# A change to a kernel

A Trainium2 kernel in raw Bass. Each change is traced through the code before it is run; then its result is given, and at the end why.

## The inputs

From the reference program:

~~~python
D_MODEL = 1024
BATCH = 1
SEQ = 256
DEPTH = 1
HEAD_DIM = 64
FOX_HEADS = 8
NSA_HEADS = 8
NSA_GROUPS = 2
NSA_HPG = NSA_HEADS // NSA_GROUPS
BRANCH_WIDTH = 512
N_BRANCH = 2
N_NSA_BRANCH = 3
ROPE_DIM = HEAD_DIM // 4
ROPE_THETA = 500000.0
Q_BLOCK = 128
CMP_LEN = 32
CMP_STRIDE = 16
CMP_HIDDEN = 2 * HEAD_DIM
SLC_LEN = 64
SLC_TOP = 16
WINDOW = 512
FORGET_BIAS_INIT = 4.0
FORCED_SCORE = 1e9
NEG_INF = -1e30
PEER_HEADS = 8
N_KEYS = 128
N_EXPERTS = N_KEYS * N_KEYS
PEER_QDIM = 256
PEER_TOPK = 16
PEER_CHUNK = 128
RMS_EPS = 1e-6
KV_WIDTH = NSA_GROUPS * HEAD_DIM
IN_SPLITS = (BRANCH_WIDTH, BRANCH_WIDTH, BRANCH_WIDTH, FOX_HEADS, BRANCH_WIDTH,
             KV_WIDTH, KV_WIDTH, KV_WIDTH, KV_WIDTH, KV_WIDTH, KV_WIDTH,
             NSA_HEADS * N_NSA_BRANCH, N_BRANCH * D_MODEL)
D_IN = sum(IN_SPLITS)
DELTA_HEAD_DIM = 128
DELTA_WIDTH = D_MODEL // 2
N_DELTA_HEADS = DELTA_WIDTH // DELTA_HEAD_DIM
SHORT_CONV = 5
CHUNK = 64
POOL_WINDOWS = (2, 4, 8, 16)
def setup_inputs(seed=0):
    out = dict(first_inputs(seed))
    for name, value in second_inputs(seed + 1).items():
        if name != "x":
            out[name + "_2"] = value
    return out
def setup_inputs(seed=0):
    import zlib
    import numpy as np
    out = dict(_drawn_inputs(seed))
    spreads = {}
    factors = {'norm_mix': 4.918,
     'fox_f_bias': 16.986,
     'nsa_cmp_pos': 7.747,
     'norm_ffn': 17.191,
     'norm_mix_w_2': 3.113,
     'head_norm_w_2': 5.809,
     'pool_scale_2': 4.03,
     'norm_ffn_w_2': 4.252,
     'norm_final_w_2': 8.081}
    for name, (base, spread) in spreads.items():
        noise = np.random.default_rng([zlib.crc32(name.encode()), seed]).standard_normal(out[name].shape)
        drawn = base * np.exp(spread * noise) if base else spread * noise
        out[name] = __import__('jax').numpy.asarray(drawn.astype(out[name].dtype))
    for name, factor in factors.items():
        out[name] = (out[name] * factor).astype(out[name].dtype)
    return out
~~~

## The kernel

This version passes the check below. Parts that the changes do not touch are left out, as marked.

~~~python
import concourse.bass as bass
from concourse import mybir
from contextlib import ExitStack
F32 = mybir.dt.float32
F32R = mybir.dt.float32r
U32 = mybir.dt.uint32
ALU = mybir.AluOpType
ACT = mybir.ActivationFunctionType
AX = mybir.AxisListType
P = 128
D = 1024
KB = D // P
S = 256
NT = S // P
HW = 1024
PW = 2048
# ... lines 17 to 21 left out
NKEYS = 128
NEXP, CAP = 16, 32
# ... lines 24 to 30 stand in the diff
    def __call__(self, ins):
        self.n += 1
        ins.then_inc(self.sem, 1)
        self.eng.wait_ge(self.sem, self.n)
class Carve:
    def __init__(self, tile):
        self.tile, self.at = tile, 0
    def __call__(self, *shape):
# ... lines 39 to 43 left out
        names = "abcd"[:len(shape)]
        if len(shape) > 1:
# ... lines 46 to 56 stand in the diff
        sync.dma_start(self.piece(g), src).then_inc(self.loaded[g % self.slots], 16)
    def arrived(self, eng, g, turn=0):
        eng.wait_ge(self.loaded[g % self.slots], 16 * (g // self.slots + 1) + 16 * turn)
def build_kernel(nc, A, out):
    ctx = ExitStack()
    with ctx:
        def sb(stack, name, shape, dt=F32):
            return stack.enter_context(nc.sbuf_tensor(name, shape, dt))
# ... lines 65 to 67 left out
        def sem(name):
            stage_sems.append(nc.alloc_semaphore(name))
            return stage_sems[-1]
# ... lines 71 to 76 left out
        h = sb(ctx, "h", [P, NT, D])
        gains = sb(ctx, "gains", [P, 4, KB])
        ss = sb(ctx, "ss", [P, 4])
# ... lines 80 to 86 stand in the diff
        chain_act, chain_dve = lasting_sem("chain_act"), lasting_sem("chain_dve")
        links = {}
# ... lines 89 to 94 left out
        T.nc, T.A, T.ctx, T.sb, T.sem, T.link, T.ps = nc, A, ctx, sb, sem, link, ps
# ... lines 96 to 101 stand in the diff
        T.stream1 = stream1
        def stream2(g):
            return A["stream2"][g]
        T.stream2 = stream2
        x_loaded = sem("x_loaded")
        with nc.Block() as block:
            @block.sync
            def _(sync):
# ... lines 110 to 116 stand in the diff
                act.dma_start(ident[:, :], A["ident"]).then_inc(consts_loaded, 16)
                act.wait_ge(consts_loaded, 32)
                act.wait_ge(x_loaded, 16)
        T.hT_stack = ExitStack()
        T.hT = sb(T.hT_stack, "hT", [P, KB, S])
        T.split_stack = ExitStack()
        split_tiles(T, T.split_stack, "first")
        mixer1(T)
        merge_and_peer(T)
        first.close()
        next_block()
        T.hT = sb(ctx, "hT2", [P, KB, S])
        second_block(T)
def split_tiles(T, stack, name):
# ... lines 131 to 137 stand in the diff
    bank_ready, bank_free = sem(f"{name}_bank_ready"), sem(f"{name}_bank_free")
# ... lines 139 to 145 stand in the diff
        xs = T.sb(stack, f"{name}_xs", [P, NT, D])
    def pieces_of(eng, body):
        done = 0
        for mode, pieces, dst, func in groups:
            loops = (pieces - 1) // 4 if per == 2 and pieces >= 8 else 0
# ... lines 151 to 157 left out
    def raw(u):
# ... lines 159 to 162 left out
    with nc.Block() as block:
        @block.sync
        def _(sync):
            refill(sync)
        @block.scalar
        def _(act):
            for t in range(NT):
                nc.scalar.activation(xs[:, t, :], h[:, t, :], ACT.Square, accum_out=ss[:, t:t + 1]).then_inc(squares_done, 1)
# ... lines 171 to 177 stand in the diff
            if n_split:
                split_high(0, 0)
                split_high(1, 0)
            for b in range(TB):
                act.wait_ge(bank_ready, b + 1)
                for kk in range(2):
                    k = 2 * b + kk
                    nc.scalar.activation(hT[:, k, :], ps[:, b, kk * S:(kk + 1) * S], ACT.Copy,
                                         scale=T.gains[:, gain, k:k + 1]).then_inc(bank_free, 1)
                if n_split:
                    act.wait_ge(bank_free, 2 * (b + 1))
                    nc.scalar.activation(T.parts[:, 0, 2 * b:2 * b + 2, :], hT[:, 2 * b:2 * b + 2, :], ACT.Copy).then_inc(h_high, 1)
            def body(group, p, n, i):
# ... lines 191 to 196 left out
                else:
# ... lines 198 to 203 stand in the diff
            dve.wait_ge(squares_done, NT)
            nc.vector.tensor_scalar(ss[:, 2:4], ss[:, 0:2], 1.0 / D, EPS, ALU.mult, ALU.add).then_inc(mean_done, 1)
            dve.wait_ge(root_done, 1)
            link(nc.vector.reciprocal(ss[:, 2:4], ss[:, 2:4]))
            for t in range(NT):
                nc.vector.tensor_scalar(xs[:, t, :], h[:, t, :], ss[:, 2 + t:3 + t], None, ALU.mult).then_inc(scaled, 1)
            def split_low(u, i):
                dve.wait_ge(w_high, i * 8 + (u + 1))
                high, low = parts_of(u)
                nc.vector.tensor_tensor(low, raw(u), high.bitcast(F32), ALU.subtract).then_inc(w_low, 1)
            if n_split:
                split_low(0, 0)
                split_low(1, 0)
                for b in range(TB):
                    dve.wait_ge(h_high, b + 1)
                    two = slice(2 * b, 2 * b + 2)
                    nc.vector.tensor_tensor(T.parts[:, 1, two, :], hT[:, two, :], T.parts[:, 0, two, :].bitcast(F32),
                                            ALU.subtract).then_inc(h_low, 1)
# ... lines 222 to 227 left out
        def _(pe):
# ... lines 229 to 239 left out
            def body(group, p, n, i):
                mode, bank = group[0], n % 4
                pe.wait_ge(bank_free, i * 4 + (KB + n - 3))
                for half in range(2):
                    g = g0 + (2 * n + half if per == 2 else n)
                    if mode == "F":
# ... lines 246 to 248 left out
                        for k in range(KB):
                            for m, (w, x) in enumerate(((wh, 0), (wl, 0), (wh, 1))):
                                last = nc.tensor.matmul(ps[:, bank, half * S:(half + 1) * S], w[:, k, :], T.parts[:, x, k, :],
                                                        start=(k == 0 and m == 0), stop=(k == KB - 1 and m == 2))
                                if k == 0 and m == 0 and (per == 2 or half == 1):
                                    last.then_inc(ring.used, 1)
# ... lines 255 to 261 stand in the diff
                            for k in range(KB):
                                last = nc.tensor.matmul(ps[:, bank, at:at + P], hT[:, k, t * P:(t + 1) * P], w[:, k, :],
                                                        start=(k == 0), stop=(k == KB - 1))
                        last.then_inc(ring.used, 1)
                    else:
                        if half == 0:
                            ring.arrived(pe, g)
                        w = ring.piece(g).rearrange("p (k c) -> p k c", k=KB)
# ... lines 270 to 272 left out
                        if half == 1:
                            last.then_inc(ring.used, 1)
            pieces_of(pe, body)
            small(pe, small_done)
# ... lines 277 to 283 stand in the diff
EARLY_GATES = 6
G_ATT = G_GATE[EARLY_GATES]
def mixer1(T):
    nc, A, ps, sem = T.nc, T.A, T.ps, T.sem
    stack = ExitStack()
    sb = lambda name, shape: T.sb(stack, name, shape)
    h, hT, ident, ring = T.h, T.hT, T.ident, T.ring1
# ... lines 291 to 307 left out
    def refill(sync):
# ... lines 309 to 313 left out
    def small(pe, done):
# ... lines 315 to 317 left out
        for t in range(NT):
            for k in range(KB):
# ... lines 320 to 329 stand in the diff
    ones_row = carve(S)
# ... lines 331 to 336 left out
    vcmp = sb("vcmp", [16, 2, DH])
# ... lines 338 to 355 stand in the diff
        pe.wait_ge(gate_low, u + 1)
        wh, wl = gate_parts(u)
        for k in range(KB):
            for m, (w, x) in enumerate(((wh, 0), (wl, 0), (wh, 1))):
                last = nc.tensor.matmul(ps[:, 7, (u % 2) * S:(u % 2 + 1) * S], w[:, k, :], T.parts[:, x, k, :],
                                        start=(k == 0 and m == 0), stop=(k == KB - 1 and m == 2))
                if k == 0 and m == 0:
                    last.then_inc(ring.used, 1)
        last.then_inc(gate_done, 1)
    def gate_keep(act, pair):
        act.wait_ge(gate_done, 2 * pair + 2)
        at = MERGE + 2 * pair
        nc.scalar.activation(proj[:, at:at + 2, :].rearrange("p b s -> p (b s)"), ps[:, 7, :], ACT.Copy).then_inc(gate_kept, 1)
    with nc.Block() as block:
        @block.sync
        def _(sync):
            for g in range(G_MIXED + RING1, G_ATT + RING1):
# ... lines 373 to 379 stand in the diff
            def rotate(j):
                b = NQ + 2 * j
                if j >= 2:
                    pe.wait_ge(rot_used, j - 1)
                nc.tensor.matmul(ps[:, j % 2, :], rot[:, :], proj[:, b:b + 2, :].rearrange("p b s -> p (b s)"),
                                 start=True, stop=True).then_inc(rot_done, 1)
            def compress(i):
                j, lh = i // 4, i % 4
                ring.arrived(pe, G_CMP[i])
                w1 = ring.piece(G_CMP[i]).rearrange("p (l c) -> p l c", l=8)
# ... lines 390 to 394 left out
                                                stop=(lh == 3 and ll >= 6), tile_position=(lo, at))
# ... lines 396 to 416 stand in the diff
                pe.wait_ge(hsum_ready, j + 1)
                for grp in range(2):
                    for par in range(2):
                        at = 64 * grp + 32 * par
# ... lines 421 to 427 stand in the diff
                                 start=True, stop=True)
            for grp in range(2):
# ... lines 430 to 450 stand in the diff
            gate_split_high(act, 3)
# ... lines 452 to 466 stand in the diff
            nc.vector.memset(kb[:, :, :, NCMP:], 0.0).then_inc(kb_ready, 1)
# ... lines 468 to 507 left out
FOX, CMP, SLC, WIN = range(4)
def attention(T, stack, proj, vtok, gates, clog, kcmp, vcmp, causal, mask_cmp, sel8,
              gate_split_high, gate_split_low, gate_unit, gate_keep):
    nc, A, ps, sem = T.nc, T.A, T.ps, T.sem
    ring = T.ring1
# ... lines 513 to 530 left out
    late = {3 * p + i: EARLY_GATES + 2 * p + i for p in range(5) for i in range(2)}
    with nc.Block() as block:
        @block.sync
        def _(sync):
            for g in range(G_ATT + RING1, G_BRANCH + RING1):
# ... lines 536 to 542 stand in the diff
            def gate(n):
                if n in late:
                    gate_unit(pe, late[n])
# ... lines 546 to 579 left out
            def values(n):
# ... lines 581 to 583 left out
                first = kind in (FOX, CMP)
                done = sum(1 for u in units[:n] if u[2] in (FOX, WIN))
# ... lines 586 to 635 left out
        def _(act):
# ... lines 637 to 644 left out
            def evacuate(n):
# ... lines 646 to 651 left out
                nc.scalar.activation(pT[0:rows, n % 2, :, 0:blocks, :], src, ACT.Copy).then_inc(pt_sb, 1)
            def output(n):
                t, hg, kind = units[n]
                if kind in (FOX, WIN):
                    act.wait_ge(values_done, n + 1)
                    nc.scalar.activation(yT[:, kind == WIN, 2 * hg:2 * hg + 2, t * P:(t + 1) * P],
                                         ps[:, 6, 0:2 * P].rearrange("p (a s) -> p a s", a=2), ACT.Copy).then_inc(out_sb, 1)
            def gate(n):
# ... lines 660 to 662 left out
                u = EARLY_GATES + 2 * p + 2
                if n % 3 == 1 and u < 16:
                    gate_split_high(act, u)
                if n % 3 == 2:
# ... lines 667 to 672 stand in the diff
def merge_and_peer(T):
    nc, A, ps, sem, ring = T.nc, T.A, T.ps, T.sem, T.ring1
    h, hT, ident = T.h, T.hT, T.ident
    arena, yT, proj = T.arena, T.yT, T.proj
    stack = ExitStack()
    UNITS = NT * HEADS
    PICKS = UNITS * TOPK
# ... lines 680 to 694 left out
    assert carve.at <= 6 * 2 * D
    xs = sc[:, 1, :, :].rearrange("p (t k) c -> p t (k c)", t=NT)
    block16 = lambda i: arena[:, 2 * D * i:2 * D * (i + 1)]
# ... lines 698 to 704 stand in the diff
    spare = T.sb(stack, "peer_slot", [P, 2 * D])
    slot_of = [block16(i) for i in range(6, 12)] + [spare[:, :]]
    AT_ONCE = len(slot_of)
    slot_of += [block16(12), block16(14), block16(15)]
    AFTER_OUT = len(slot_of)
# ... lines 710 to 716 stand in the diff
    uses, turn, before = {}, [], []
    for n in range(PICKS):
        past = uses.setdefault(place_of(n), [])
# ... lines 720 to 731 stand in the diff
        "peer_dot", "peer_gelu", "peer_coef", "peer_diag", "peer_slot_free", "peer_res"))
# ... lines 733 to 735 left out
    landed = [sem(f"peer_landed{i}") for i in range(len(slot_of))]
    xrow = lambda t: ps[:, 2 * t:2 * t + 2, :].rearrange("p b d -> p (b d)")
    tok = lambda t: slice(t * P, (t + 1) * P)
    SPREAD = range(HEADS - 3)
# ... lines 740 to 760 stand in the diff
                pool.wait_ge(idx_ready, u + 1)
                for k in range(TOPK):
                    n = u * TOPK + k
                    if before[n] is not None:
# ... lines 765 to 767 left out
                    elif place_of(n) >= AFTER_OUT:
# ... lines 769 to 775 stand in the diff
        @block.tensor
        def _(pe):
            for c in range(4):
                if c >= 2:
                    pe.wait_ge(up_used, 2 * (c - 1))
                for half in range(2):
                    g = G_BRANCH + 2 * c + half
                    ring.arrived(pe, g)
                    w = ring.piece(g).rearrange("p (k c) -> p k c", k=KB)
                    for n in range(2):
                        for k in range(4):
                            last = nc.tensor.matmul(ps[:, 2 * (c % 2) + n, half * S:(half + 1) * S], w[:, 4 * n + k, :],
# ... lines 788 to 807 stand in the diff
            def transposes(t):
                for b in range(2):
                    pe.wait_ge(scaled, 2 * t + b + 1)
                    for k in range(4):
                        last = nc.tensor.transpose(ps[:, 2 * t + b, k * P:(k + 1) * P], xs[:, t, (4 * b + k) * P:(4 * b + k + 1) * P],
# ... lines 813 to 828 left out
            def queries(u):
# ... lines 830 to 834 left out
                for k in range(KB):
                    for m, (w, x) in enumerate(((wh, 0), (wl, 0), (wh, 1))):
# ... lines 837 to 843 stand in the diff
                pe.wait_ge(sc_sb, hd)
# ... lines 845 to 850 left out
            def picks(j):
                for n in range(G * j, G * j + G):
                    t, first, last_pick = n // (PICKS // NT), n % (PICKS // NT) == 0, (n + 1) % (PICKS // NT) == 0
# ... lines 854 to 861 left out
            pe.wait_ge(wq_loaded, 32)
# ... lines 863 to 887 left out
        def _(act):
            for c in range(4):
                for n in range(2):
                    nc.scalar.activation(gate_of(c, n), gate_of(c, n), ACT.Sigmoid).then_inc(gate_open, 1)
            nc.scalar.activation(ssq[:, 12:13], ident[:, 0:1], ACT.Sqrt)
            def squares(t, b):
                act.wait_ge(res_done, 2 * t + b + 1)
# ... lines 895 to 905 left out
            def first_keep_queries(t):
                act.wait_ge(q0_ps, t + 1)
                nc.scalar.activation(qT[:, 0, :, tok(t)], ps[:, 2 + 4 * t:4 + 4 * t, 0:P], ACT.Copy).then_inc(q_sb, 1)
            def first_keep_scores(t):
                act.wait_ge(sc_ps, t + 1)
                nc.scalar.activation(sc[:, t, 0:2, :], ps[:, (7, 2)[t], 0:2 * NKEYS].rearrange("p (c k) -> p c k", c=2),
                                     ACT.Copy).then_inc(sc_sb, 1)
            def parts_high(t):
                act.wait_ge(h_act, 4 * (t + 1))
# ... lines 915 to 921 stand in the diff
            def keep_queries(hd):
                act.wait_ge(unit_done, 2 * hd)
                nc.scalar.activation(qT[:, hd % 4, :, :].rearrange("p c s -> p (c s)"), ps[:, 6 + hd % 2, :], ACT.Copy).then_inc(q_sb, 1)
            def keep_scores(hd):
                act.wait_ge(sc_ps, hd + 2)
                nc.scalar.activation(sc[:, :, 2 * hd:2 * hd + 2, :], ps[:, 2 + hd % 2, :].rearrange("p (t c k) -> p t c k", t=NT, c=2),
                                     ACT.Copy).then_inc(sc_sb, 1)
# ... lines 929 to 979 left out
        def _(dve):
            link = T.link(dve, "dve", T.chain_dve)
            for c in range(4):
                dve.wait_ge(gate_open, 2 * (c + 1))
                dve.wait_ge(ring.used, G_BRANCH + 2 * (c + 1))
                if c >= 2:
                    dve.wait_ge(merge_ready, c - 1)
                for n in range(2):
                    nc.vector.tensor_tensor(mt[:, c % 2, n, :], ps[:, 2 * (c % 2) + n, :], gate_of(c, n), ALU.mult).then_inc(up_used, 1)
                dve.wait_ge(up_used, 2 * (c + 1))
# ... lines 990 to 999 stand in the diff
                dve.wait_ge(squares_done, 2 * t + 1)
                link(nc.vector.tensor_scalar(ssq[:, 4 + t:5 + t], ssq[:, 2 * t:2 * t + 1], 1.0 / D, EPS, ALU.mult, ALU.add))
                dve.wait_ge(squares_done, 2 * t + 2)
                nc.vector.scalar_tensor_tensor(ssq[:, 6 + t:7 + t], ssq[:, 2 * t + 1:2 * t + 2], 1.0 / D, ssq[:, 4 + t:5 + t],
                                               ALU.mult, ALU.add).then_inc(mean_done, 1)
            def scale(t):
                dve.wait_ge(root_done, t + 1)
                link(nc.vector.reciprocal(ssq[:, 10 + t:11 + t], ssq[:, 8 + t:9 + t]))
                for b in range(2):
                    cols = slice(b * BANK, (b + 1) * BANK)
                    nc.vector.tensor_scalar(xs[:, t, cols], h[:, t, cols], ssq[:, 10 + t:11 + t], None, ALU.mult).then_inc(scaled, 1)
# ... lines 1011 to 1015 left out
            def parts_low(t):
                dve.wait_ge(h_high, t + 1)
                nc.vector.tensor_tensor(T.parts[:, 1, :, tok(t)], hT[:, :, tok(t)], T.parts[:, 0, :, tok(t)].bitcast(F32),
                                        ALU.subtract).then_inc(h_low, 1)
            def split_low(u):
                dve.wait_ge(w_high, u - 1)
                high, low = parts_of(u)
                nc.vector.tensor_tensor(low, raw(u), high.bitcast(F32), ALU.subtract).then_inc(w_low, 1)
# ... lines 1024 to 1052 left out
            def places(u):
# ... lines 1054 to 1136 left out
def norm_tokens(T, name, sync_extra):
    nc, A, ps, sem, h, ss = T.nc, T.A, T.ps, T.sem, T.h, T.ss
    stack = ExitStack()
    gain = T.sb(stack, f"{name}_gain", [P, D])
# ... lines 1141 to 1143 left out
    with nc.Block() as block:
        @block.sync
        def _(sync):
            sync.dma_start(gain[:, :], A[name]).then_inc(gain_loaded, 16)
            sync_extra(sync)
        @block.scalar
        def _(act):
            for t in range(NT):
                nc.scalar.activation(junk[:, :], h[:, t, :], ACT.Square, accum_out=ss[:, t:t + 1]).then_inc(squares, 1)
                act.wait_ge(squares, t + 1)
            act.wait_ge(mean, 1)
            nc.scalar.activation(ss[:, 2:4], ss[:, 2:4], ACT.Sqrt).then_inc(root, 1)
        @block.vector
        def _(dve):
            link = T.link(dve, "dve", T.chain_dve)
            dve.wait_ge(squares, NT)
            nc.vector.tensor_scalar(ss[:, 2:4], ss[:, 0:2], 1.0 / D, EPS, ALU.mult, ALU.add).then_inc(mean, 1)
            dve.wait_ge(root, 1)
            link(nc.vector.reciprocal(ss[:, 2:4], ss[:, 2:4]))
            dve.wait_ge(gain_loaded, 16)
            for t in range(NT):
                nc.vector.scalar_tensor_tensor(h[:, t, :], h[:, t, :], ss[:, 2 + t:3 + t], gain[:, :], ALU.mult,
                                               ALU.mult).then_inc(normed, 1)
    stack.close()
class ExpertRing:
    def __init__(self, arena, loaded, used):
        self.buf = arena[:, 0:RING3 * PW].rearrange("p (n c) -> p n c", n=RING3)
        self.loaded, self.used = loaded, used
    def piece(self, i):
        place = i % RING3
        if place < RING2:
            place = (place + G2_EXP) % RING2
        return self.buf[:, place, :]
    def arrived(self, eng, i, pair=0):
        eng.wait_ge(self.loaded[i % RING3], 16 * (i // RING3 + 1) + pair * (16 * PAIR // RING3))
# ... lines 1179 to 1181 left out
PER = 3 * KB
PAIR = 2 * PER
LEVELS = 6
# ... lines 1185 to 1191 stand in the diff
        for g in range(RING2):
            ring.issue(sync, g, A["stream2"][g])
    norm_tokens(T, "norm_final", start_ring)
    stack = ExitStack()
    sb = lambda name, *shape: T.sb(stack, name, [P, *shape])
    high_c = Carve(high)
# ... lines 1198 to 1202 left out
    xs = more(NT, D)
# ... lines 1204 to 1223 left out
    c2 = sem("second_consts")
    def refill(sync):
# ... lines 1226 to 1229 left out
    def small(pe, done):
# ... lines 1231 to 1242 left out
    T.low = T.sb(stack, "low", [P, 4 * PW])
# ... lines 1244 to 1380 left out
    nc, A, ps, sem = T.nc, T.A, T.ps, T.sem
    h, ident, ring = T.h, T.ident, T.ring2
# ... lines 1383 to 1439 left out
        def _(pool):
            pool.wait_ge(eg_ready, 4)
            for d in range(2):
                for t in range(NT):
                    col = 63 if d == 0 else 0
                    ends = eg[:, :, d, t, :].rearrange("p c (h s) -> p c h s", h=DHEADS)[:, :, :, col]
                    last = nc.gpsimd.tensor_copy(egl[:, t, d, :, :], ends)
            last.then_inc(egl_ready, 1)
            for b in range(4):
                rows = eg[:, :, b % 2, b // 2, :].rearrange("p c (h s) -> p h c s", h=DHEADS)
                cols = slice((b // 2) * P, (b // 2 + 1) * P)
                nc.gpsimd.tensor_tensor(grp(qdec, b).rearrange("p h (c s) -> p h c s", c=2),
                                        qkT[:, 0, :, cols].rearrange("p h (c s) -> p h c s", c=2), rows, ALU.mult)
        @block.scalar
        def _(act):
            for d in range(2):
                act.wait_ge(d2_in, d + 1)
                nc.scalar.activation(side(qkm, d), side(qkm, d), ACT.Exp).then_inc(d2_ready, 1)
            for n in range(4):
                d, ch = n // 2, n % 2
                act.wait_ge(row_ps, 2 + n + 1)
                nc.scalar.activation(eg[:, ch, d, :, :].rearrange("p t s -> p (t s)"), ps[:, 2 * ch + d, :], ACT.Exp).then_inc(eg_ready, 1)
            act.wait_ge(scal_sb, 1)
            nc.scalar.activation(scal[:, 2, :], scal[:, 2, :], ACT.Exp).then_inc(scal_exp, 1)
            nc.scalar.activation(scal[:, 4, :], scal[:, 0, :], ACT.Exp).then_inc(scal_exp, 1)
# ... lines 1465 to 1498 left out
        def _(pool):
            for n in range(STEPS):
                lev, b = n // 4, n % 4
                if n >= 2:
                    pool.wait_ge(p_ps, n - 1)
                if 2 <= n < 6:
                    pool.wait_ge(x_done, xs_after(n - 2))
                nc.gpsimd.tensor_tensor(alt(n), own(at, b), masks[:, b % 2, lev, :].unsqueeze(1).broadcast_to([P, 4, CH]),
                                        ALU.mult).then_inc(alt_ready, 1)
                if 12 <= n < 16:
                    g = n - 12
                    nc.gpsimd.tensor_tensor(grp(kdec, g), tok2[:, 0, g // 2, :, :],
                                            scal[:, 2, 4 * g:4 * g + 4].unsqueeze(2).broadcast_to([P, 4, P]), ALU.mult)
# ... lines 1512 to 1550 left out
        def _(act):
            for n in range(4, STEPS):
                act.wait_ge(p_ps, n + 1)
                if n >= 6:
                    act.wait_ge(xx_ps, n - 5)
                nc.scalar.activation(pb(n), bank_own(n % 2), ACT.Copy).then_inc(p_sb, 1)
# ... lines 1557 to 1695 left out
        def _(act):
            for b in range(4):
                act.wait_ge(wu_ps, 2 * b + 1)
                both = ps[:, 3 * (b % 2):3 * (b % 2) + 2, 0:DHEADS * CH].rearrange("p a (h c) -> p h a c", h=DHEADS)
                nc.scalar.activation(grp(wT, b).rearrange("p h (a c) -> p h a c", a=2), both, ACT.Copy).then_inc(w_sb, 1)
            for n, (st, d) in enumerate(steps):
                c, u0, cols, t, half = place(st, d)
                act.wait_ge(o_ps, n + 1)
                nc.scalar.activation(od[:, d, :, c * CH:(c + 1) * CH], ps[:, 4 + d, 0:S].rearrange("p (h s) -> p h s", h=4),
                                     ACT.Copy).then_inc(o_sb, 1)
            act.wait_ge(on_ms, 1)
            nc.scalar.activation(orn[:, :], orn[:, :], ACT.Sqrt).then_inc(on_rt, 1)
# ... lines 1708 to 1710 left out
        def _(sync):
            for i in range(RING2):
                sync.wait_ge(ring.used, G2_EXP - RING2 + i + 1)
                sync.dma_start(T.expert_ring.piece(i), A["experts_in"][0, i // KB, i % KB]).then_inc(T.expert_ring.loaded[i], 16)
        @block.tensor
        def _(pe):
            for c in range(4):
                ring.arrived(pe, G2_OUT + c)
                w = ring.piece(G2_OUT + c).rearrange("p (k c) -> p k c", k=KB)
                for t in range(NT):
                    for k in range(KB):
                        last = nc.tensor.matmul(ps[:, c, t * S:(t + 1) * S], oT[:, k, t * P:(t + 1) * P], w[:, k, :],
                                                start=(k == 0), stop=(k == KB - 1))
                last.then_inc(ring.used, 1)
        @block.vector
        def _(dve):
            for c in range(4):
                dve.wait_ge(ring.used, G2_OUT + c + 1)
                x = h[:, :, 256 * c:256 * (c + 1)]
                nc.vector.tensor_tensor(x, x, ps[:, c, :].rearrange("p (t c) -> p t c", t=NT), ALU.add).then_inc(res2, 1)
    stack.close()
    experts(T)
def experts(T):
    nc, A, ps, sem = T.nc, T.A, T.ps, T.sem
    h, hT, ident, ring = T.h, T.hT, T.ident, T.expert_ring
# ... lines 1736 to 1738 left out
    xs = low_c(NT, D)
# ... lines 1740 to 1746 left out
    sb = lambda name, *shape: T.sb(stack, name, [P, *shape])
# ... lines 1748 to 1757 left out
    c3 = sem("expert_consts")
    def refill(sync):
# ... lines 1760 to 1763 left out
    def small(pe, done):
# ... lines 1765 to 1808 left out
        def _(act):
            act.wait_ge(ex_sub, 1)
            nc.scalar.activation(probs[:, :, :], probs[:, :, :], ACT.Exp).then_inc(ex_exp, 1)
            nc.scalar.activation(xs_parts[:, 0, :, :], xs[:, :, :], ACT.Copy).then_inc(xs_high, 1)
            for k in range(KB):
                act.wait_ge(xg_ps, k + 1)
                nc.scalar.activation(xg[:, k, :], ps[:, k % 4, :], ACT.Copy, scale=T.gains[:, 3, k:k + 1]).then_inc(xg_sb, 1)
        @block.gpsimd
        def _(pool):
            pool.wait_ge(xs_high, 1)
            nc.gpsimd.tensor_tensor(xs_parts[:, 1, :, :], xs[:, :, :], xs_parts[:, 0, :, :].bitcast(F32), ALU.subtract).then_inc(xs_low, 1)
# ... lines 1820 to 1843 left out
    o_normed, out_ps = [sem(f"fin_normed{t}") for t in range(NT)], sem("fin_out_ps")
    used = lambda n, e: e * PER + n
# ... lines 1846 to 1964 left out
        def _(pool):
            pool.wait_ge(o_gain, 16)
            for half in range(2):
                cols_h = slice(half * BANK, (half + 1) * BANK)
                pool.wait_ge(h_ready, 2 * half + 2)
                nc.gpsimd.tensor_tensor(gained[:, cols_h], h[:, 1, cols_h], gain_f[:, cols_h], ALU.mult).then_inc(o_gained, 1)
    stack.close()
    expert_stack.close()
def host_arrays(inputs):
# ... lines 1974 to 2008 left out
    small = np.zeros((KB, P, 160), f32)
# ... lines 2010 to 2104 left out
~~~

## The check

Each version is built for the chip and then run in the instruction-level simulator with its race detector on. The run must end, and the outputs must be finite and agree with the reference within bounds. A version can fail by a data race, a semaphore race, a deadlock, NaN or inf, wrong values, a read of memory that it has not written, or a refusal by the build. The simulator fills memory that was never written with NaN and refuses most reads of bytes that still belong to an earlier tile.

## Change 1, to the kernel above

~~~diff
--- before.py
+++ after.py
@@ -24,7 +24,7 @@
 EPS = 1e-6
 NEG = -1e30
 SCALE = DH ** -0.5
-RING1, RING2, RING3 = 4, 8, 16
+RING1, RING2, RING3 = 8, 8, 16
 class Link:
     def __init__(self, eng, sem, n=0):
         self.eng, self.sem, self.n = eng, sem, n
@@ -46,11 +46,10 @@
             part = part.rearrange(f"p ({' '.join(names)}) -> p {' '.join(names)}", **dict(zip(names, shape)))
         return part
 class Ring:
-    def __init__(self, buf, slots, loaded, used):
-        self.buf, self.slots, self.loaded, self.used = buf, slots, loaded, used
-        self.issued = 0
+    def __init__(self, places, loaded, used):
+        self.places, self.slots, self.loaded, self.used = places, len(places), loaded, used
     def piece(self, g):
-        return self.buf[:, g % self.slots, :]
+        return self.places[g % self.slots]
     def issue(self, sync, g, src, turn=0):
         if g >= self.slots:
             sync.wait_ge(self.used, g - self.slots + 1 + turn * self.slots)
@@ -80,7 +79,9 @@
         ps = ctx.enter_context(nc.psum_tensor("ps", [P, 8, BANK], F32))
         arena = sb(ctx, "arena", [P, NKEYS * S])
         first = ExitStack()
-        ring1 = Ring(sb(first, "ring1", [P, RING1, HW]), RING1, [sem(f"ring1_loaded{i}") for i in range(RING1)], sem("ring1_used"))
+        ring1_tile = sb(first, "ring1", [P, 4, HW])
+        ring1 = Ring([ring1_tile[:, i, :] for i in range(4)] + [arena[:, (28 + i) * HW:(29 + i) * HW] for i in range(RING1 - 4)],
+                     [sem(f"ring1_loaded{i}") for i in range(RING1)], sem("ring1_used"))
         ring3_sems = [lasting_sem(f"ring3_loaded{i}") for i in range(RING3)], lasting_sem("ring3_used")
         ring2_sems = [lasting_sem(f"ring2_loaded{i}") for i in range(RING2)], lasting_sem("ring2_used")
         consts_loaded = sem("consts_loaded")
@@ -96,6 +97,7 @@
         T.chain_act, T.chain_dve = chain_act, chain_dve
         T.ident, T.h, T.gains, T.ss = ident, h, gains, ss
         T.out, T.arena = out, arena
+        T.ring1_tile = ring1_tile
         T.ring1, T.ring2_sems, T.ring3_sems = ring1, ring2_sems, ring3_sems
         def stream1(g):
             return A["stream1"][g]
@@ -110,7 +112,6 @@
                 sync.dma_start(h[:, :, :], A["x"].rearrange("(t p) d -> p t d", p=P)).then_inc(x_loaded, 16)
                 for g in range(RING1):
                     ring1.issue(sync, g, stream1(g))
-                ring1.issued = RING1
             @block.scalar
             def _(act):
                 act.dma_start(gains[:, :, :], A["gains"]).then_inc(consts_loaded, 16)
@@ -131,7 +132,7 @@
     r = lambda n, shape: stack.enter_context(T.nc.sbuf_tensor(f"{name}_{n}", [P, *shape], F32R))
     T.parts = r("h_parts", (2, KB, S))
     T.w_parts = r("w_parts", (2, 2, HW))
-def front(T, name, gain, ring, g0, groups, small, refill, xs=None):
+def front(T, name, gain, ring, g0, groups, small, refill, xs=None, late_gates=None):
     nc, ps, hT, h, ss = T.nc, T.ps, T.hT, T.h, T.ss
     sem = T.sem
     squares_done, mean_done, root_done, scaled = (sem(f"{name}_{s}") for s in ("squares", "mean", "root", "scaled"))
@@ -139,7 +140,7 @@
     small_done = sem(f"{name}_small_done")
     h_high, h_low, w_high, w_low, unit_done = (sem(f"{name}_{s}") for s in ("h_high", "h_low", "w_high", "w_low", "unit_done"))
     TB = 4
-    per = 2 if ring.slots == RING1 else 1
+    per = 2 if ring is T.ring1 else 1
     n_split = sum(g[1] for g in groups if g[0] == "F")
     stack = ExitStack()
     if xs is None:
@@ -171,7 +172,7 @@
             act.wait_ge(mean_done, 1)
             nc.scalar.activation(ss[:, 2:4], ss[:, 2:4], ACT.Sqrt).then_inc(root_done, 1)
             def split_high(u, i):
-                ring.arrived(act, g0 + (u if per == 2 else u // 2), i * 2)
+                ring.arrived(act, g0 + (u if per == 2 else u // 2), i)
                 if u >= 2:
                     act.wait_ge(unit_done, i * 8 + (u - 1))
                 nc.scalar.activation(parts_of(u)[0], raw(u), ACT.Copy).then_inc(w_high, 1)
@@ -198,6 +199,14 @@
                     act.wait_ge(ring.used, g0 + per * (n + 1))
                 nc.scalar.activation(dst[:, i * 4 + p, :], ps[:, n % 4, :], func).then_inc(bank_free, 1)
             pieces_of(act, body)
+            if late_gates:
+                late_gates[0](act, 0)
+                late_gates[0](act, 1)
+        @block.gpsimd
+        def _(pool):
+            if late_gates:
+                late_gates[1](pool, 0)
+                late_gates[1](pool, 1)
         @block.vector
         def _(dve):
             link = T.link(dve, "dve", T.chain_dve)
@@ -255,7 +264,7 @@
                         last.then_inc(unit_done, 1)
                         continue
                     if per == 2:
-                        ring.arrived(pe, g, i * 2)
+                        ring.arrived(pe, g, i)
                         w = raw(2 * n + half)
                         for t in range(NT):
                             at = t * S + half * P
@@ -277,7 +286,7 @@
     stack.close()
     return small_done
 FQ, FK, NQ, KSL, KWN, KC, VC, MERGE = 0, 4, 8, 12, 14, 16, 17, 18
-MIXED = ("c0 c1 m0 c2 c3 m1 c4 c5 m2 c6 c7 m3 m4 m5 m6 m7 m8 m9 m10 m11 m12 m13 m14 m15").split()
+MIXED = ("m0 c0 c1 c2 c3 m1 c4 c5 c6 c7 m2 m3 m4 m5 m6 m7 m8 m9 m10 m11 m12 m13 m14 m15").split()
 G_MIXED, G_BRANCH, G_OUT, G_WQ, G_PEER = 24, 48, 56, 64, 80
 G_CMP = [G_MIXED + MIXED.index(f"c{i}") for i in range(8)]
 G_GATE = [G_MIXED + MIXED.index(f"m{i}") for i in range(16)]
@@ -320,10 +329,22 @@
                 last = nc.tensor.matmul(ps[:, 5, t * 24:(t + 1) * 24], hT[:, k, t * P:(t + 1) * P],
                                         small_w[:, k, P:P + 24], start=(k == 0), stop=(k == KB - 1))
         last.then_inc(done, 1)
+    gate_high, gate_low, gate_done, gate_kept = [sem(f"merge_{n}") for n in ("high", "low", "done", "kept")]
+    gate_raw = lambda u: ring.piece(G_GATE[u]).rearrange("p (k c) -> p k c", k=KB)
+    gate_parts = lambda u: [T.w_parts[:, u % 2, a, :].rearrange("p (k c) -> p k c", k=KB) for a in range(2)]
+    def gate_split_high(act, u):
+        ring.arrived(act, G_GATE[u])
+        if u >= 2:
+            act.wait_ge(gate_done, u - 1)
+        nc.scalar.activation(gate_parts(u)[0], gate_raw(u), ACT.Copy).then_inc(gate_high, 1)
+    def gate_split_low(pool, u):
+        pool.wait_ge(gate_high, u + 1)
+        high, low = gate_parts(u)
+        nc.gpsimd.tensor_tensor(low, gate_raw(u), high.bitcast(F32), ALU.subtract).then_inc(gate_low, 1)
     pieces = lambda t, a, b: t[:, 2 * a:2 * b, :].rearrange("p (n c) s -> p n (c s)", c=2)
     vdst = vtok[:, :, :, :].rearrange("p n t c -> p n (t c)")
     front(T, "mix", 0, ring, 0, [("F", 9, pieces(proj, 0, 9), ACT.Copy),
-                                 ("T", 3, vdst, ACT.Copy)], small, refill, xs=T.arena[:, -NT * D:].rearrange("p (t d) -> p t d", t=NT))
+                                 ("T", 3, vdst, ACT.Copy)], small, refill, xs=T.arena[:, 20 * D:22 * D].rearrange("p (t d) -> p t d", t=NT), late_gates=(gate_split_high, gate_split_low))
     gates = sb("gates", [P, NT, 24])
     clog = carve(2, S)
     ft = carve(4, S)
@@ -338,18 +359,6 @@
     rot_done, rot_used, kb_ready, hid_ps, hid_ready = (sem(n) for n in ("rot_done", "rot_used", "kb_ready", "hid_ps", "hid_ready"))
     hsum_ready = sem("hsum_ready")
     kc_ps, kc_sb, kcr_ps, fz_ready, fe_ready, gates_ready = (sem(n) for n in ("kc_ps", "kc_sb", "kcr_ps", "fz_ready", "fe_ready", "gates_ready"))
-    gate_high, gate_low, gate_done, gate_kept = [sem(f"merge_{n}") for n in ("high", "low", "done", "kept")]
-    gate_raw = lambda u: ring.piece(G_GATE[u]).rearrange("p (k c) -> p k c", k=KB)
-    gate_parts = lambda u: [T.w_parts[:, u % 2, a, :].rearrange("p (k c) -> p k c", k=KB) for a in range(2)]
-    def gate_split_high(act, u):
-        ring.arrived(act, G_GATE[u])
-        if u >= 2:
-            act.wait_ge(gate_done, u - 1)
-        nc.scalar.activation(gate_parts(u)[0], gate_raw(u), ACT.Copy).then_inc(gate_high, 1)
-    def gate_split_low(pool, u):
-        pool.wait_ge(gate_high, u + 1)
-        high, low = gate_parts(u)
-        nc.gpsimd.tensor_tensor(low, gate_raw(u), high.bitcast(F32), ALU.subtract).then_inc(gate_low, 1)
     def gate_unit(pe, u):
         if u >= 2 and u % 2 == 0:
             pe.wait_ge(gate_kept, u // 2)
@@ -373,7 +382,7 @@
                 ring.issue(sync, g, T.stream1(g))
         @block.gpsimd
         def _(pool):
-            for u in range(EARLY_GATES + 2):
+            for u in range(2, EARLY_GATES + 1):
                 gate_split_low(pool, u)
         @block.tensor
         def _(pe):
@@ -396,21 +405,20 @@
                 last.then_inc(ring.used, 1)
             rotate(0)
             rotate(1)
+            gate_unit(pe, 0)
             pe.wait_ge(kb_ready, 5)
             compress(0)
             compress(1)
-            gate_unit(pe, 0)
-            rotate(2)
             compress(2)
             compress(3)
             gate_unit(pe, 1)
-            rotate(3)
+            rotate(2)
             compress(4)
             compress(5)
-            gate_unit(pe, 2)
             compress(6)
             compress(7)
-            gate_unit(pe, 3)
+            rotate(3)
+            gate_unit(pe, 2)
             pe.wait_ge(fz_ready, 1)
             pe.wait_ge(gates_ready, 1)
             for j in range(2):
@@ -421,7 +429,7 @@
                         last = nc.tensor.matmul(ps[:, 4 + j, 16 * grp:16 * grp + NCMP], hsum[:, j, :],
                                                 ident[:, at:at + NCMP], start=(par == 0), stop=(par == 1))
                 last.then_inc(hid_ps, 1)
-            gate_unit(pe, 4)
+            gate_unit(pe, 3)
             pe.wait_ge(hid_ready, 4)
             for grp in range(2):
                 nc.tensor.matmul(ps[:, 6, 16 * grp:16 * grp + NCMP], w2[:, 0, :], hid[:, 0, grp, 0:NCMP],
@@ -430,21 +438,20 @@
                 last = nc.tensor.matmul(ps[0:NCMP, 6, P + DH * grp:P + DH * (grp + 1)], hid[:, 1, grp, 0:NCMP],
                                         w2[:, 1, 0:DH], start=True, stop=True)
             last.then_inc(kc_ps, 1)
-            gate_unit(pe, 5)
+            gate_unit(pe, 4)
             pe.wait_ge(kc_sb, 1)
             nc.tensor.matmul(ps[:, 0, 0:32], rot[:, :], kc_raw[:, :, :].rearrange("p g n -> p (g n)"),
                              start=True, stop=True).then_inc(kcr_ps, 1)
+            gate_unit(pe, 5)
         @block.scalar
         def _(act):
             link = T.link(act, "act", T.chain_act)
-            gate_split_high(act, 0)
             nc.scalar.activation(gates[:, :, :], ps[:, 5, 0:48].rearrange("p (t c) -> p t c", t=NT), ACT.Sigmoid).then_inc(gates_ready, 1)
+            gate_split_high(act, 2)
             act.wait_ge(fz_ready, 1)
             link(nc.scalar.activation(ft[:, 2, :], ft[:, 0, :], ACT.Abs))
             link(nc.scalar.activation(ft[:, 2, :], ft[:, 2, :], ACT.Exp, scale=-1.0))
             nc.scalar.activation(ft[:, 2, :], ft[:, 2, :], ACT.Ln, bias=1.0).then_inc(fe_ready, 1)
-            gate_split_high(act, 1)
-            gate_split_high(act, 2)
             act.wait_ge(ring.used, G_CMP[3] + 1)
             nc.scalar.activation(hsum[:, 0, :], ps[:, 2, 0:P], ACT.Copy).then_inc(hsum_ready, 1)
             gate_keep(act, 0)
@@ -452,15 +459,13 @@
             act.wait_ge(ring.used, G_CMP[7] + 1)
             nc.scalar.activation(hsum[:, 1, :], ps[:, 3, 0:P], ACT.Copy).then_inc(hsum_ready, 1)
             gate_split_high(act, 4)
-            gate_keep(act, 1)
-            gate_split_high(act, 5)
             for j in range(2):
                 act.wait_ge(hid_ps, j + 1)
                 for grp in range(2):
                     nc.scalar.activation(hid[:, j, grp, 0:NCMP], ps[:, 4 + j, 16 * grp:16 * grp + NCMP], ACT.Gelu).then_inc(hid_ready, 1)
+            gate_keep(act, 1)
+            gate_split_high(act, 5)
             gate_split_high(act, 6)
-            gate_keep(act, 2)
-            gate_split_high(act, 7)
         @block.vector
         def _(dve):
             link = T.link(dve, "dve", T.chain_dve)
@@ -536,7 +541,7 @@
                 ring.issue(sync, g, T.stream1(g))
         @block.gpsimd
         def _(pool):
-            for u in range(EARLY_GATES + 2, 16):
+            for u in range(EARLY_GATES + 1, 16):
                 gate_split_low(pool, u)
         @block.tensor
         def _(pe):
@@ -667,6 +672,8 @@
                     gate_keep(act, u // 2 - 1)
                     if u < 16:
                         gate_split_high(act, u + 1)
+            gate_keep(act, EARLY_GATES // 2 - 1)
+            gate_split_high(act, EARLY_GATES + 1)
             stages(exps, None, evacuate, output, also=gate)
     stack.close()
     T.yT, T.proj = yT, proj
@@ -698,7 +705,7 @@
     merged = block16(12).rearrange("p (k s) -> p k s", k=KB)
     mt = block16(13).rearrange("p (a n s) -> p a n s", a=2, n=2)
     first_wq = block16(13).rearrange("p (u k c) -> p u k c", u=2, k=KB)
-    out_kept = arena[:, 2 * D * 14:].rearrange("p (c k n) -> p c k n", c=4, k=KB)
+    late_ring = Ring([T.ring1_tile[:, i, :] for i in range(4)], [sem(f"wq_loaded{i}") for i in range(4)], sem("wq_used"))
     gain = T.sb(stack, "ffn_gain", [P, D])
     iota16 = T.sb(stack, "iota16", [P, TOPK])
     ssq = T.sb(stack, "ffn_ss", [P, 16])
@@ -710,7 +717,7 @@
     slot_of += [block16(13), hT[:, :, :].rearrange("p k s -> p (k s)")]
     EARLY = len(slot_of)
     slot_of += [block16(0), block16(1)]
-    slot_of += [ring.buf[:, 2 * i:2 * i + 2, :].rearrange("p a c -> p (a c)") for i in range(2)]
+    slot_of += [T.ring1_tile[:, 2 * i:2 * i + 2, :].rearrange("p a c -> p (a c)") for i in range(2)]
     GROWN = 7 * EARLY
     place_of = lambda n: n % EARLY if n < GROWN else (n - GROWN) % len(slot_of)
     slot = lambda n: slot_of[place_of(n)]
@@ -720,12 +727,11 @@
         before.append(past[-1] if past else None)
         past.append(n)
         turn.append(len(past))
-    RG_OUT, RG_WQ = G_BRANCH + 8, G_BRANCH + 12
-    raw = lambda u: ring.piece(RG_WQ + u - 2).rearrange("p (k c) -> p k c", k=KB)
+    raw = lambda u: late_ring.piece(u - 2).rearrange("p (k c) -> p k c", k=KB)
     parts_of = lambda u: [T.w_parts[:, u % 2, a, :].rearrange("p (k c) -> p k c", k=KB) for a in range(2)]
     gate_of = lambda c, n: proj[:, MERGE + 8 * n + 2 * c:MERGE + 8 * n + 2 * c + 2, :].rearrange("p b s -> p (b s)")
-    up_used, merge_ready, gate_open, out_loaded, out_ps, res_done = (sem(n) for n in (
-        "up_used", "merge_ready", "gate_open", "out_loaded", "out_ps", "res_done"))
+    up_used, merge_ready, gate_open, out_ps, res_done = (sem(n) for n in (
+        "up_used", "merge_ready", "gate_open", "out_ps", "res_done"))
     peer_consts, subk_loaded, wq_loaded, sc_ps, sc_sb, idx_ready, max_ready, exp_done = (sem(n) for n in (
         "peer_consts", "peer_subk", "first_wq", "key_sc_ps", "key_sc_sb", "peer_idx", "peer_max", "peer_exp"))
     dot_done, gelu_done, coef_ready, diag_ready, slot_free, peer_res = (sem(n) for n in (
@@ -740,21 +746,18 @@
     with nc.Block() as block:
         @block.sync
         def _(sync):
-            for c in range(4):
-                sync.dma_start(out_kept[:, c, :, :].rearrange("p k n -> p (k n)"), T.stream1(G_OUT + c)).then_inc(out_loaded, 16)
             for i in range(2):
                 sync.dma_start(subk[:, HEADS * i:HEADS * (i + 1), :], A["subkeys"][:, i]).then_inc(subk_loaded, 16)
             sync.dma_start(gain[:, :], A["norm_ffn"]).then_inc(peer_consts, 16)
             sync.dma_start(iota16[:, :], A["iota16"]).then_inc(peer_consts, 16)
-            for g in range(G_BRANCH + RING1, RG_OUT):
+            for g in range(G_OUT, G_WQ):
                 ring.issue(sync, g, T.stream1(g))
-            for g in range(RG_OUT, RG_WQ):
-                ring.issue(sync, g, T.stream1(G_OUT + 4 + g - RG_OUT))
             sync.wait_ge(merge_ready, 4)
             for u in range(2):
                 sync.dma_start(first_wq[:, u, :, :].rearrange("p k c -> p (k c)"), T.stream1(G_WQ + u)).then_inc(wq_loaded, 16)
+            sync.wait_ge(ring.used, G_OUT + 4)
             for u in range(2, WQ):
-                ring.issue(sync, RG_WQ + u - 2, T.stream1(G_WQ + u))
+                late_ring.issue(sync, u - 2, T.stream1(G_WQ + u))
         @block.gpsimd
         def _(pool):
             for u in range(UNITS):
@@ -769,7 +772,7 @@
                         pool.wait_ge(q0_ps, 2)
                         pool.wait_ge(h_low, 2)
                     elif place_of(n) >= AT_ONCE:
-                        pool.wait_ge(ring.used, RG_WQ)
+                        pool.wait_ge(ring.used, G_WQ)
                     nc.gpsimd.indirect_dma_start(slot(n), None, A["peer"],
                                                  bass.IndirectOffsetOnAxis(ap=idx[:, u % 3, k:k + 1], axis=0)
                                                  ).then_inc(landed[place_of(n)], 16)
@@ -788,20 +791,16 @@
                                                     yT[:, n, k, :], start=(k == 0), stop=(k == 3))
                     last.then_inc(ring.used, 1)
             pe.wait_ge(merge_ready, 4)
-            pe.wait_ge(out_loaded, 64)
             def project(t):
                 for c in range(8):
                     if t == NT - 1 and c == 4:
                         pe.wait_ge(sc_sb, 1)
-                    if c < 4:
-                        w = out_kept[:, c, :, :]
-                    else:
-                        ring.arrived(pe, RG_OUT + c - 4)
-                        w = ring.piece(RG_OUT + c - 4).rearrange("p (k c) -> p k c", k=KB)
+                    ring.arrived(pe, G_OUT + c)
+                    w = ring.piece(G_OUT + c).rearrange("p (k c) -> p k c", k=KB)
                     for k in range(KB):
                         last = nc.tensor.matmul(ps[:, 4 + 2 * t + c // 4, (c % 4) * P:(c % 4 + 1) * P], merged[:, k, tok(t)],
                                                 w[:, k, :], start=(k == 0), stop=(k == KB - 1))
-                    if t == NT - 1 and c >= 4:
+                    if t == NT - 1:
                         last.then_inc(ring.used, 1)
                     elif c % 4 == 3:
                         last.then_inc(out_ps, 1)
@@ -837,7 +836,7 @@
                         last = nc.tensor.matmul(ps[:, 6 + hd % 2, half * S:(half + 1) * S], w[:, k, :], T.parts[:, x, k, :],
                                                 start=(k == 0 and m == 0), stop=(k == KB - 1 and m == 2))
                         if k == 0 and m == 0:
-                            last.then_inc(ring.used, 1)
+                            last.then_inc(late_ring.used, 1)
                 last.then_inc(unit_done, 1)
             def scores(hd):
                 pe.wait_ge(q_sb, hd + 2)
@@ -915,7 +914,7 @@
                 act.wait_ge(h_dve, 4 * (t + 1))
                 nc.scalar.activation(T.parts[:, 0, :, tok(t)], hT[:, :, tok(t)], ACT.Copy).then_inc(h_high, 1)
             def split_high(u):
-                ring.arrived(act, RG_WQ + u - 2)
+                late_ring.arrived(act, u - 2)
                 if u >= 4:
                     act.wait_ge(unit_done, u - 3)
                 nc.scalar.activation(parts_of(u)[0], raw(u), ACT.Copy).then_inc(w_high, 1)
@@ -990,10 +989,10 @@
                 nc.vector.tensor_tensor(merged[:, 2 * c:2 * c + 2, :].rearrange("p b s -> p (b s)"),
                                         mt[:, c % 2, 0, :], mt[:, c % 2, 1, :], ALU.add).then_inc(merge_ready, 1)
             def residual(t, b):
-                if t == NT - 1 and b == 1:
-                    dve.wait_ge(ring.used, RG_WQ)
+                if t == NT - 1:
+                    dve.wait_ge(ring.used, G_OUT + 4 * (b + 1))
                 else:
-                    dve.wait_ge(out_ps, 2 * t + b + 1)
+                    dve.wait_ge(out_ps, b + 1)
                 x = h[:, t, b * BANK:(b + 1) * BANK]
                 nc.vector.tensor_tensor(x, x, ps[:, 4 + 2 * t + b, :], ALU.add).then_inc(res_done, 1)
             def mean(t):
@@ -1185,7 +1184,7 @@
 def second_block(T):
     nc, A, ps, sem = T.nc, T.A, T.ps, T.sem
     h, hT, ident = T.h, T.hT, T.ident
-    ring = T.ring2 = Ring(T.arena[:, 0:RING2 * PW].rearrange("p (n c) -> p n c", n=RING2), RING2, *T.ring2_sems)
+    ring = T.ring2 = Ring([T.arena[:, i * PW:(i + 1) * PW] for i in range(RING2)], *T.ring2_sems)
     high = T.arena[:, RING2 * PW:]
     T.expert_ring = ExpertRing(T.arena, *T.ring3_sems)
     def start_ring(sync):
~~~

### Trace

**1. Hunks in order.**
- `RING1` 4→8. `Ring` takes a list of places. Four are in `ring1_tile`; four are arena columns 28·1024 to 32·1024 (blocks 14, 15). `issued` goes.
- `front`: `per` is tested by identity, the turn goes `i*2`→`i`, and `late_gates` runs on ACT and on a new gpsimd stream.
- `MIXED` is reordered. The gate semaphores and helpers move ahead of `front`. `xs` moves from block 15 to 20·D:22·D (block 10).
- Mixer block: PE, ACT and pool orders for gate units change. Attention: pool starts at 7, and ACT first keeps pair 2 and splits 7.
- Merge: `out_kept` and `out_loaded` go, output weights ride ring1 as g 56..63, and `late_ring` covers `ring1_tile` for the query weights. Residual waits change.
- `ring2` is built from a list.

**2. Ring turns in `front`.** A loop trip covers n=0..3 with two pieces each, so 8 pieces. With 8 slots that is one turn: `ring.arrived(pe, g, i)` waits 16·(g//8+1)+16·i. For g=3, i=1 that is 32, the second load of slot 3, meaning piece 11. The last F units, 16 and 17, want 48 on slots 0 and 1, which is correct. `piece(g)` repeats every 8, so the unrolled address holds. Ring2 also has 8 slots, and `ring is T.ring1` keeps its `per` at 1, where `loops` is 0 and i drops out. Its gpsimd stream is empty because `late_gates` is None.

**3. Refill.** The body of mixer1's `refill` is left out. The following block starts at `G_MIXED + RING1` = 32, so refill must have issued 8..31. An unchanged body written in `RING1` does that. A hard-coded one would not. This stays unseen.

**4. Early gate splits in `front`.** Does ACT overwrite `w_parts` while PE still reads units 16 and 17? The last T drain has `act.wait_ge(ring.used, g0 + per * (n + 1))`, which is 24 at n=11. The matmul signalling 24 follows all F matmuls, and the tensor page states that matmuls complete in program order. ACT then writes the high halves, and pool writes the low ones after `gate_high` 1 and 2. DVE's last touch of those buffers precedes PE's read. Pieces m0=24 and m1=29 need `used` 17 and 22, both reached. Operands are SBUF only, so the PSUM bar on GpSimd does not apply.

**5. Consumption order against `MIXED`.** The list is m0, c0-c3, m1, c4-c7, m2, m3, ... PE runs gate 0, compress 0-3, gate 1, rotate 2, compress 4-7, rotate 3, gates 2, 3, 4, 5. The orders match, so the cumulative `ring.used` names pieces properly. ACT's `G_CMP[3] + 1` = 29 is reached exactly after c3, and `G_CMP[7] + 1` = 34 after c7.

**6. Can ACT's early `gate_split_high(act, 2)` deadlock?** It waits for piece 34, issued once `used` ≥ 27, and for `gate_done` ≥ 1. So PE must pass `pe.wait_ge(kb_ready, 5)` and finish compress 0 and 1 before ACT reaches the Abs/Exp/Ln chain. A DVE wait on `fe_ready` ahead of the fifth `kb_ready` would close a cycle. The first DVE instruction is the `kb` memset with `kb_ready`; the other four are in left-out lines. Their natural place is directly after it, but this cannot be closed from print.

**7. Remaining mixer waits.**
- Gate 2: `gate_kept` ≥ 1 comes from `gate_keep(act, 0)` after `gate_done` 2, and `gate_low` 3 follows high 2.
- ACT high 3 needs `gate_done` 2. High 4 needs 3, given by gate 2; `hsum_ready` 2 is already posted by then.
- PE's gate 3 needs low 4. Both Gelu pairs need `hid_ps`, posted before gate 3.
- Gate 4 needs `gate_kept` 2, from keep(1) on `gate_done` 4. High 5 needs 4; high 6 needs 5.
- Gate 5 needs low 6.

No cycle appears. Pool does 2..6 here and 7..15 later, matching ACT's set.

**8. Banks.** Gate 0 now writes bank 7 before `kb_ready`. Could bank 7 still hold projections from `small`? Sigmoid reads bank 5. PE waits `fz_ready` and `gates_ready` exactly before writing banks `4 + j`, which places those results in banks 4 and 5. Pieces drain banks 0-3 and the block boundary follows. Rotates keep `rot_used` as guard.

**9. Attention entry.** Pair 2's keep waits `gate_done` 6. Unit 6 at n=0 waits `gate_kept` 3, so bank 7 is not overwritten early. High 7 waits 6, and unit 7 at n=1 gets it. At n=1 u=8 is split after `gate_done` 7; at n=2 keep(3) and split 9 follow. The last trip has u=16, keep(7), no split. The mixer block issues up to 45, needing `used` 38 = 24 + 14 pieces, which is met. Attention issues 46..55.

**10. Output weights.** g=56..63 wait `used` 49..56, all branch releases. `arrived` for 56 asks 16·8=128, the eighth load of slot 0. `project(1)` releases once per c, giving 57..64. `late_ring` writes slots 0-3 after `ring.used` ≥ 60, and c=0..3 of t=1 are the last readers of 56..59, so that closes. Its own fifth load waits for `late_ring.used` 1, posted once the split copies exist. Blocks 12, 14 and 15 as gather slots wait `ring.used` 64, after every output matmul.

**11. Residual.** At t=0, `out_ps` gets two increments, waited as 1 and 2. At t=1, `G_OUT + 4 * (b + 1)` = 60 and 64, covering bank 6 then bank 7. While DVE reads bank 6, PE writes bank 7 after `sc_sb`. No bank is shared. A left-out wait for `out_ps` 3 would hang, but none is printed.

**12. Arena overlays.** Blocks 14 and 15 are now live from the start, and xs is in block 10. In merge, proj's gates and yT must lie outside blocks 14/15. Mixer and attention scratch offsets are in left-out lines. SBUF does not grow, as the slots reuse the arena. Eight semaphores net are added; the total cannot be formed.

**13. Weighing.** All printed counts agree: pieces, turns, gate pairs, output releases. The residual risks are an unseen arena overlay and the `kb_ready` order from step 6. The riskiest new access is `late_ring` overwriting `ring1_tile`, closed by `sync.wait_ge(ring.used, G_OUT + 4)`. The forecast is a pass.

Verdict before the run: it passes the check (chance of passing: 77 in 100).

### Result

The version passed the check. It also gave the right result on a Trainium2 chip.

## Why change 1 passed

A near version failed with a data race:

~~~text
RaceCondition: Single-core race (core 0)
WRITE(ring1) without proper synchronization with prior op READ(ring1) which is Pool instruction #8, but this WRITE is only synchronized with Pool instructions through #7. The current op is SDMA packets on HWDGE queue of SP (qSPDynamicHW) engines 0,1,2,3,4,5,6,7,8,9,10,11,12,13,14,15 (#51 on engine 0).
Prior Instruction I-837 :  PL TensorTensor wait:S[merge_high]>=3 out=[dt.float32r@first_w_parts_set+1024:[[4096, 128], [1, 1024]]] in=[dt.float32@ring1_set:[[4096, 128], [1, 1024]], dt.float32@first_w_parts_set:[[4096, 128], [1, 1024]]] op=AluOpType.subtract  update:S[merge_low]++1
[cut]
~~~

From that version to this one:

~~~diff
--- before.py
+++ after.py
@@ -287,5 +287,5 @@
     return small_done
 FQ, FK, NQ, KSL, KWN, KC, VC, MERGE = 0, 4, 8, 12, 14, 16, 17, 18
-MIXED = ("m0 c0 c1 m1 c2 c3 c4 c5 m2 c6 c7 m3 m4 m5 m6 m7 m8 m9 m10 m11 m12 m13 m14 m15").split()
+MIXED = ("m0 c0 c1 c2 c3 m1 c4 c5 c6 c7 m2 m3 m4 m5 m6 m7 m8 m9 m10 m11 m12 m13 m14 m15").split()
 G_MIXED, G_BRANCH, G_OUT, G_WQ, G_PEER = 24, 48, 56, 64, 80
 G_CMP = [G_MIXED + MIXED.index(f"c{i}") for i in range(8)]
~~~

The easiest place to break is a `MIXED` order that PE does not follow. `ring.used` is one count, and `issue` waits for `g - self.slots + 1`, so any g+1 releases are taken to mean that piece g is free. That rule comes from the code.

PE releases m0, c0-c3, m1, c4-c7, m2, giving 25 to 35. The passing `MIXED` has that order: m2 is piece 34, slot 2, refilled by piece 42 at `used` 35. Release 35 is m2's own, issued after `pe.wait_ge(gate_low, u + 1)` with 3, so Pool has finished reading the raw piece.

In the near version m2 stands at index 8: piece 32, slot 0. Its refill, piece 40, waits for 33, which PE posts at c6, two releases before m2. Nothing then orders the DMA after Pool's read. The message fits: a Pool subtract waiting `S[merge_high]>=3` (u=2), reading `ring1_set` at offset 0 (slot 0), against an SP DMA write ordered only through Pool #7. The message does not give the writing piece's number; by the counts it is likely 40. m1, piece 27 there, was also freed too early: its refill, piece 35, waits for 28, which PE posts at c2, two releases before m1's own 30. That does no harm, because both of its splits, the only reads of the raw piece, lie in `front`, before that block.

The trace in hindsight. Step 5 decided it: it laid PE's consumption beside `MIXED` and concluded that cumulative `ring.used` names the right pieces. It did not spell out the m2 case (piece 34, refill 42, release 35), and step 13 ranked `late_ring` as the riskiest access instead. Steps 3, 6 and 12 rested on left-out lines: the body of `refill`, the other four `kb_ready` increments and the arena offsets; step 8 inferred the banks of `small` partly from waits. The pass settles those doubts for the simulator, and the separate chip run gave the right result.

To carry over. When a ring is freed by one cumulative release count, compare the list that numbers its pieces with the order in which the consumer releases them, and check that each refill's threshold is reached only after every engine's read of that piece.
